# A change to a kernel

A Trainium2 kernel in raw Bass. Each change is traced through the code before it is run; then its result is given, and at the end why.

## The inputs

From the reference program:

~~~python
D_MODEL = 1024
BATCH = 1
SEQ = 256
DEPTH = 2
D_MIX = D_MODEL
HEAD_DIM = 64
RET_HEADS = 4
RET_WIDTH = RET_HEADS * HEAD_DIM
RET_CHUNK = 128
ROPE_BASE = 10000.0
NSA_HEADS = 8
NSA_KV_HEADS = 2
NSA_GROUP = NSA_HEADS // NSA_KV_HEADS
NSA_WIDTH = NSA_HEADS * HEAD_DIM
NSA_KV_WIDTH = NSA_KV_HEADS * HEAD_DIM
CMP_LEN = 32
CMP_STRIDE = 16
SEL_LEN = 64
N_SELECT = 16
WINDOW = 512
NSA_QBLOCK = 64
N_BRANCH = 3
FORCE_SCORE = 1.0e4
LRU_WIDTH = D_MIX - RET_WIDTH - NSA_WIDTH
LRU_BLOCKS = 4
LRU_BLOCK_DIM = LRU_WIDTH // LRU_BLOCKS
CONV_WIDTH = 4
LRU_C = 8.0
DEEPNORM_ALPHA = (2.0 * DEPTH) ** 0.25
DEEPNORM_BETA = (8.0 * DEPTH) ** -0.25
LN_EPS = 1e-5
IN_SIZES = (RET_WIDTH,) * 4 + (NSA_WIDTH,) + (NSA_KV_WIDTH,) * 6 + (NSA_WIDTH, NSA_HEADS * N_BRANCH, LRU_WIDTH, LRU_WIDTH)
D_IN = sum(IN_SIZES)
IN_SPLIT_POINTS = tuple(int(v) for v in np.cumsum(IN_SIZES)[:-1])
DEPTH_2 = 1
GRID_W = 64
CTX_LEN = 256
EPS = 1e-6
MLSTM_HEADS = 4
MLSTM_DH = 128
MLSTM_CHUNK = 128
def setup_inputs(seed=0):
    out = dict(first_inputs(seed))
    for name, value in second_inputs(seed + 1).items():
        if name != "x":
            out[name + "_2"] = value
    return out
def setup_inputs(seed=0):
    import zlib
    import numpy as np
    out = dict(_drawn_inputs(seed))
    spreads = {}
    factors = {'lru_b_a': 8.0,
     'lru_b_x': 8.0,
     'norm_mix_g_2': 3.138,
     'mlstm_norm_g_2': 16.994,
     'attn_q_norm_g_2': 8.0,
     'attn_k_norm_g_2': 8.0,
     'attn_sink_2': 8.0,
     'norm_ffn_g_2': 4.5}
    for name, (base, spread) in spreads.items():
        noise = np.random.default_rng([zlib.crc32(name.encode()), seed]).standard_normal(out[name].shape)
        drawn = base * np.exp(spread * noise) if base else spread * noise
        out[name] = __import__('jax').numpy.asarray(drawn.astype(out[name].dtype))
    for name, factor in factors.items():
        out[name] = (out[name] * factor).astype(out[name].dtype)
    return out
~~~

## The kernel

This version passes the check below. Parts that the changes do not touch are left out, as marked.

~~~python
import concourse.bass as bass
from concourse import mybir
from contextlib import ExitStack
import numpy as np
F32 = mybir.dt.float32
I32 = mybir.dt.int32
U32 = mybir.dt.uint32
ALU = mybir.AluOpType
ACT = mybir.ActivationFunctionType
AX = mybir.AxisListType
P = 128
D = 1024
KC = D // P
S = 256
TT = S // P
DEPTH = 2
HD = 64
# ... lines 18 to 25 left out
MH = 4
# ... lines 27 to 44 left out
C_ID = 0
# ... lines 46 to 51 left out
C_SINB = C_COSB + TT * HD
C_MM = C_SINB + TT * HD
# ... lines 54 to 59 left out
C_END = C_ONE + 1
# ... lines 61 to 64 left out
V_ADA = V_MG + 2
# ... lines 66 to 83 left out
    half = HD // 2
# ... lines 85 to 97 left out
    full = np.full((P, P), NEG)
# ... lines 99 to 114 left out
def view(ap, offset, dims):
    return bass.AP(ap.tensor, ap.offset + offset, [list(ap.ap[0])] + [list(d) for d in dims])
def every(ap, n, axis=1):
# ... lines 118 to 120 left out
def program(nc, a, out):
    ctx = ExitStack()
    sems = {}
    def sem(name):
        if name not in sems:
            sems[name] = ctx.enter_context(nc.semaphore(name))
        return sems[name]
    def sb(name, width, dt=F32):
        return ctx.enter_context(nc.sbuf_tensor(name, [P, width], dt))
    with ctx:
        const = sb("const", C_END)
# ... lines 132 to 134 left out
        hT_all = sb("hT", KC * 512)
# ... lines 136 to 138 left out
        def take_small(n):
            at = used["s"]
            used["s"] += n
            assert used["s"] <= SMALL
            return small[:, at:at + n]
# ... lines 144 to 167 left out
        ident = const[:, C_ID:C_ID + P]
        x3 = x[:, :].rearrange("p (t d) -> p t d", t=TT)
        hT = hT_all[:, :].rearrange("p (k s) -> p k s", k=KC)
# ... lines 171 to 205 left out
        cond = [take(D).rearrange("p (k c) -> p k c", k=4), hT[:, 0:4, 0:S]]
        cond_tmp = [probsT[:, j, :].rearrange("p (k c) -> p k c", k=4) for j in range(2)]
        sq_out = hT[:, 4:8, 0:S]
        used["a"] = 0
        mkT = take(MH * 512).rearrange("p (h s) -> p h s", h=MH)
        mv = take(4 * 512).rearrange("p (t c) -> p t c", t=4)
        akv = take(4 * 256).rearrange("p (t c) -> p t c", t=4)
# ... lines 213 to 219 left out
        rt_b = take(512)
        aq = take(TT * 512).rearrange("p (t c) -> p t c", t=TT)
        probs2 = take(3 * 512).rearrange("p (j c) -> p j c", j=3)
        probs2T = take(2 * 512).rearrange("p (j c) -> p j c", j=2)
        hl = take(TT * D).rearrange("p (t d) -> p t d", t=TT)
        mqT = take(MH * S).rearrange("p (h s) -> p h s", h=MH)
# ... lines 226 to 228 left out
        soft = hl
        softT = arena[:, 9 * D + TT * 512:9 * D + TT * 512 + 2 * D].rearrange("p (j c) -> p j c", j=2)
        aT = take(4 * S).rearrange("p (k s) -> p k s", k=4)
        norm_g = take(512)
        gates = take(8 * 512).rearrange("p (j c) -> p j c", j=8)
        rows_at = used["a"]
# ... lines 235 to 241 stand in the diff
        assert used["a"] <= ARENA
        used["a"] = 9 * D
        h2 = take(TT * D).rearrange("p (t d) -> p t d", t=TT)
        pqT = take(16 * S).rearrange("p (l s) -> p l s", l=16)
        score = take(TT * 16 * NKEY).rearrange("p (t l n) -> p t l n", t=TT, l=16)
        cand = take(TOPK * TOPK)
        hot, hot_b = rt_b[:, 0:TOPK * TOPK], rt_b[:, TOPK * TOPK:2 * TOPK * TOPK]
# ... lines 249 to 270 left out
        pair = ([arena[:, r * 2 * D:(r + 1) * 2 * D] for r in range(3)] + [take(2 * D) for _ in range(3)]
# ... lines 272 to 290 left out
        sub = hT[:, :, 0:S].rearrange("p k (j n) -> p k j n", j=2)
# ... lines 292 to 298 left out
        neg_max = take_small(6 * 2).rearrange("p (j b) -> p j b", j=6)
        sums = take_small(TT * 24).rearrange("p (t h b) -> p t h b", t=TT, h=8)
        gates3 = take_small(TT * 24).rearrange("p (t h b) -> p t h b", t=TT, h=8)
        coef = take_small(4).rearrange("p (g b) -> p g b", g=2)
        coef_c = take_small(8)
        cmax = take_small(8)
        sp4 = take_small(DEPTH * 2)
        hbias = take_small(DEPTH * 4)
        stat = take_small(16)
        stat2 = take_small(16)
        var = take_small(16)
        rstd = take_small(16)
        bn = take_small(12).rearrange("p (j c) -> p j c", j=2)
        mvar = take_small(2)
        half8 = const[:, C_NEGHALF:C_NEGHALF + 8]
        sink = take_small(8)
        negsink = take_small(8)
        qk_g = take_small(2 * HD).rearrange("p (j d) -> p j d", j=2)
        nmA = take_small(TT * 8).rearrange("p (t h) -> p t h", t=TT)
        den = take_small(TT * 8).rearrange("p (t h) -> p t h", t=TT)
# ... lines 319 to 327 stand in the diff
        wg2 = take_small(KC * 16).rearrange("p (k c) -> p k c", k=KC)
        modT = take_small(6 * KC * 2).rearrange("p (m k j) -> p m k j", m=6, k=KC)
        gate_tok = take_small(4 * 16).rearrange("p (t c) -> p t c", t=4)
        lam_a = take_small(4)
        lam_b = take_small(4)
        lam_c = take_small(4)
        lam_d = take_small(4)
        lam_e = take_small(4)
        lam_f = take_small(4)
        sumsq = take_small(8)
# ... lines 338 to 343 left out
        def full(eng, name):
            j = jobs[name]
            eng.wait_ge(bank_full[j.bank], j.nth + 1)
            return psum[j.bank]
        def free(ins, name):
            ins.then_inc(bank_free[jobs[name].bank], 1)
        def taken(eng, name):
            j = jobs[name]
            eng.wait_ge(bank_free[j.bank], j.nth + 1)
        w_full = [sem(f"w_full{s}") for s in range(NW)]
        def width(chunk):
            if chunk[0] == "w1" and chunk[2] == 4:
                return KC * 280
            if chunk[0] == "w2" and chunk[2] == 2:
# ... lines 358 to 370 left out
        def _(pe):
            def job(name, kind="rot"):
                n = count[kind]
                count[kind] += 1
                bank, nth = (n % NBANK, n // NBANK) if kind == "rot" else (NBANK + n % NACC, n // NACC)
                jobs[name] = Done(bank, nth)
                if nth:
                    pe.wait_ge(bank_free[bank], nth)
                return psum[bank]
            def finish(ins, name):
                ins.then_inc(bank_full[jobs[name].bank], 1)
# ... lines 382 to 385 left out
            def w_used(chunk, name):
                chunk_last[chunk] = name
# ... lines 388 to 421 left out
            def transposes(name, blocks):
                bank = job(name)
                for j, blk in enumerate(blocks):
                    rows_in = blk.ap[0][1]
                    cols = blk.ap[-1][1]
                    ins = pe.transpose(bank[0:cols, j * P:j * P + rows_in], blk, ident[0:rows_in, 0:rows_in])
                finish(ins, name)
# ... lines 429 to 705 left out
            def attn_scores(p):
                t, r = rounds[p]
                for g in range(2):
                    half = slice(g * HD, (g + 1) * HD)
                    bank = job(("as", 2 * p + g))
                    finish(pe.matmul(bank[:, :], aqT[half, r, t * P:(t + 1) * P], akT[half, :], start=True, stop=True),
# ... lines 712 to 716 left out
            def attn_values(p):
                t, r = rounds[p]
                if r == 0:
                    job(("ao", t), "acc")
                bank = psum[jobs[("ao", t)].bank]
                for g in range(2):
                    taken(pe, ("aT_", 2 * p + g))
                for s in range(4):
                    for g in range(2):
                        half = slice(g * HD, (g + 1) * HD)
                        ins = pe.matmul(bank[half, r * P:(r + 1) * P], akv[:, s, P + g * HD:P + (g + 1) * HD],
                                        softT[:, p % 2, g * 512 + s * P:g * 512 + (s + 1) * P], start=(s == 0), stop=(s == 3))
                if r == 3:
                    finish(ins, ("ao", t))
            def branch_gate(n):
                c, t, q = n // 4, (n // 2) % 2, n % 2
                w = weights(("w2", 0, 6 + c)).rearrange("p (k c) -> p k c", k=KC)
                project(("gate", n), [hlT[:, k, t * P:(t + 1) * P] for k in range(KC)], w[:, :, q * S:(q + 1) * S], S)
                if n % 4 == 3:
                    w_used(("w2", 0, 6 + c), ("gate", n))
            def branch(name, src, half, t):
# ... lines 738 to 743 stand in the diff
                attn_transposes(p)
                if p + 2 < len(rounds):
                    attn_scores(p + 2)
                if p:
                    attn_values(p - 1)
# ... lines 749 to 777 stand in the diff
                taken(pe, ("mT_", i))
                for s in range(4):
                    ins = pe.matmul(bank[:, h * P:(h + 1) * P], probs2T[:, i % 2, s * P:(s + 1) * P],
# ... lines 781 to 813 stand in the diff
                    transposes(("gT", t, half), [mrg[:, t, (4 * half + j) * P:(4 * half + j + 1) * P] for j in range(4)])
            def out_rows(half, t):
                w = weights(("wo2", 0, half)).rearrange("p (k c) -> p k c", k=KC)
                project(("wo2", half, t), [mrgT[:, k, t * P:(t + 1) * P] for k in range(KC)], w, 512)
                if t:
                    w_used(("wo2", 0, half), ("wo2", half, t))
            def key_scores(t, j):
                bank = job(("ps", t, j))
# ... lines 822 to 825 left out
                finish(ins, ("ps", t, j))
            def first_queries(t):
# ... lines 828 to 832 left out
                bank = job(("pq0", t))
                for b in range(4):
                    ins = project_t(bank, b * P, w, b * P, xT[:, :, t * P:(t + 1) * P], P)
                finish(ins, ("pq0", t))
                for half in range(2):
                    transposes(("h2", t, half), [xT[:, 4 * half + j, t * P:(t + 1) * P] for j in range(4)])
            def queries(c, b):
                w = weights(("pq", 0, c)).rearrange("p (k c) -> p k c", k=KC)
                finish(project_t(job(("pq", c, b)), 0, w, b * P, xT, S), ("pq", c, b))
                if b == 3:
                    w_used(("pq", 0, c), ("pq", c, b))
            def key_scores_of(t, c):
                for b in range(4):
# ... lines 846 to 851 stand in the diff
            merged_transposes(1)
            out_rows(1, 0)
            for half in range(2):
                taken(pe, ("gT", 1, half))
# ... lines 856 to 858 left out
            pe.wait_ge(sem("in_sk"), 16)
# ... lines 860 to 862 left out
            w_used(("pq", 0, 0), ("pq0", 1))
# ... lines 864 to 867 left out
            for t in range(TT):
                sums_of = [job(("pv", t, half), "acc") for half in range(2)]
                for n in range(EH * TOPK):
                    at = t * EH * TOPK + n
                    pe.wait_ge(sem("diag_ready"), at + 1)
                    for half in range(2):
                        ins = pe.matmul(sums_of[half][:, :], diag[:, at % NDIAG, :], v_row[slot_of[at]][:, half * 512:(half + 1) * 512],
                                        start=(n == 0), stop=(n == EH * TOPK - 1), skip_group_check=True)
                        if n == EH * TOPK - 1 and half == 0:
                            finish(ins, ("pv", t, 0))
# ... lines 878 to 887 left out
        def _(sp):
            sp.dma_start(ident, a["const"][:, C_ID:C_ID + P]).then_inc(sem("in_ident"), 16)
            for t in range(TT):
                sp.dma_start(x3[:, t, :], a["x"][t * P:(t + 1) * P, :]).then_inc(sem(f"in_x{t}"), 16)
            for chunk in chunks:
                s, nth = place[chunk]
                if nth:
                    last = chunks[chunks.index(chunk) - NW]
                    if last[0] == "ada":
                        sp.wait_ge(sem("ada_used"), last[2] + 1)
                    else:
                        full(sp, chunk_last[last])
                kind, L, c = chunk
                dst = slot(chunk)
                src = {"cmp": lambda: a["cmp"][L], "w1": lambda: a["w1b"][L] if c == 4 else a["w1"][L, c if c < 4 else c - 1],
# ... lines 903 to 905 left out
                       "br": lambda: a["br"][c], "wo2": lambda: a["wo2"][c], "pq": lambda: a["pq"][c]}[kind]()
                sp.dma_start(dst, src).then_inc(w_full[s], 16)
                if kind == "w1" and c == 3:
                    if L:
                        sp.wait_ge(sem("x_next"), TT * L)
                    for j, name in enumerate(("ln_g", "ln_b")):
                        sp.dma_start(ln_gb[:, j, :], a[name][L:L + 1, :].to_broadcast([P, D])).then_inc(sem("in_ln"), 16)
                    if L == DEPTH - 1:
                        sp.dma_start(hc_x, a["ctx"].rearrange("(t p) d -> p t d", p=P)).then_inc(sem("in_ctx"), 16)
                if chunk == ("w1", 0, 1):
                    sp.dma_start(par[:, :], a["par"]).then_inc(sem("in_const"), 16)
                    sp.dma_start(const[:, P:], a["const"][:, P:]).then_inc(sem("in_const"), 16)
                if chunk == ("w1", 0, 2):
                    sp.dma_start(wg2, a["wg2"]).then_inc(sem("in_small"), 16)
                    sp.dma_start(sink, a["sink"].to_broadcast([P, 8])).then_inc(sem("in_small"), 16)
                    sp.dma_start(qk_g[:, 0, :], a["q_g"].to_broadcast([P, HD])).then_inc(sem("in_small"), 16)
                    sp.dma_start(qk_g[:, 1, :], a["k_g"].to_broadcast([P, HD])).then_inc(sem("in_small"), 16)
# ... lines 923 to 930 stand in the diff
                    sp.dma_start(norm_g, a["norm_g"].to_broadcast([P, 512])).then_inc(sem("in_norm_g"), 16)
            for t in range(TT):
                sp.wait_ge(sem("result"), t + 1)
                sp.dma_start(out[t * P:(t + 1) * P, :], x3[:, t, :]).then_inc(sem("stored"), 16)
            sp.wait_ge(sem("stored"), 16 * TT)
        @block.scalar
        def _(act):
            def link(ins, name, counts={}):
                counts[name] = counts.get(name, 0) + 1
                ins.then_inc(sem(name), 1)
                act.wait_ge(sem(name), counts[name])
            def copy(dst, src, scale=1.0):
                return act.activation(dst, src, ACT.Copy, scale=scale)
# ... lines 944 to 946 left out
            def modulated(name, t, half, shift, j, at):
                bank = full(act, (name, t, half))
                for b in range(4):
                    k = 4 * half + b
                    ins = act.activation(hT[:, k, at + t * P:at + (t + 1) * P], bank[:, b * P:(b + 1) * P], ACT.Identity,
                                         scale=modT[:, shift + 1, k, j:j + 1], bias=modT[:, shift, k, j:j + 1])
                free(ins, (name, t, half))
            def gate_diagonal(m):
                if m == 0:
                    act.wait_ge(sem("ada_bias"), 3)
                for k in range(KC):
                    ins = copy(g_diag[:, k * P:(k + 1) * P], ident, modT[:, 3 * m + 2, k, 0:1])
# ... lines 959 to 977 left out
            def branch_gate(n):
                bank = full(act, ("gate", n))
                free(act.activation(gates[:, n // 2, (n % 2) * S:(n % 2 + 1) * S], bank[:, 0:S], ACT.Tanh, scale=0.5), ("gate", n))
            for L in range(DEPTH):
# ... lines 982 to 985 left out
                if L == 0:
                    act.wait_ge(sem("lam_abs"), 1)
                    act.activation(lam_c, lam_b, ACT.Exp, scale=-1.0).then_inc(sem("lam_exp"), 1)
                    act.wait_ge(sem("in_cond"), 32)
                    for j in range(2):
                        act.activation(cond_tmp[j], cond[j], ACT.Tanh, scale=0.5).then_inc(sem("cond_tanh"), 1)
                    act.wait_ge(sem("lru_pad"), 1)
                for t in range(TT):
                    bank = full(act, ("lxg", L, t))
                    copy(lru_x[:, :, 3 + t * P:3 + (t + 1) * P], bank[:, 0:2 * P].rearrange("p (b s) -> p b s", b=2))
                    act.activation(tanh_buf[:, 0, t * 2 * P:(t + 1) * 2 * P], bank[:, 2 * P:4 * P], ACT.Tanh,
                                   scale=0.5).then_inc(sem("lg_tanh"), 1)
# ... lines 998 to 1002 left out
                for name, dst, col in (("lr", lru_r, 0), ("li", lru_i, 2)):
                    bank = full(act, (name, L))
                    for b in range(2):
                        ins = act.activation(dst[:, b, :], bank[:, b * S:(b + 1) * S], ACT.Tanh, scale=0.5,
                                             bias=hbias[:, L * 4 + col + b:L * 4 + col + b + 1])
# ... lines 1008 to 1012 left out
                if L == DEPTH - 1:
                    act.wait_ge(sem("in_ctx"), 16)
                    for t in range(TT):
                        act.activation(sq_out, hc_x[:, t, :].rearrange("p (k c) -> p k c", k=4), ACT.Square,
                                       accum_out=sumsq[:, t:t + 1]).then_inc(sem("rms_sq"), 1)
# ... lines 1018 to 1024 left out
                act.activation(lru_a, lru_r, ACT.Exp).then_inc(sem("lru_a"), 1)
                act.activation(lru_t, lru_r, ACT.Tanh).then_inc(sem("lru_a"), 1)
                def value_gate(t):
# ... lines 1028 to 1031 left out
                    act.activation(tanh_buf[:, 1 - t, 0:S], bank[:, S:2 * S], ACT.Tanh, scale=0.5).then_inc(sem("rg_tanh"), 1)
# ... lines 1033 to 1036 left out
                for t in range(TT):
                    act.wait_ge(sem("cmp_sub"), TT * L + t + 1)
                    act.activation(cmp_s[:, t, :, :], cmp_s[:, t, :, :], ACT.Exp).then_inc(sem("cmp_probs"), 1)
# ... lines 1040 to 1042 left out
                def exps(p):
                    t, r = rounds[p]
                    nk = (t + 1) * P
                    for g in range(2):
# ... lines 1047 to 1049 left out
                        for b in range(2):
                            ins = act.activation(of_pair(probs, p, g)[:, b * nk:(b + 1) * nk], bank[:, b * nk:(b + 1) * nk],
                                                 ACT.Exp, bias=neg_max[:, i % 6, b:b + 1],
                                                 accum_out=sums[:, t, 4 * g + r, b + 1:b + 2])
                        free(ins, ("ns", L, i))
                def gate_tanh(piece):
                    bank = full(act, ("ng", L, piece))
                    taken(act, ("rvg", L, piece // 2))
                    act.activation(tanh_buf[:, 1 - piece // 2, (piece % 2) * S:(piece % 2 + 1) * S], bank[:, 0:S], ACT.Tanh,
                                   scale=0.5).then_inc(sem("ng_tanh"), 1)
# ... lines 1060 to 1094 left out
            for t in range(TT):
                act.wait_ge(sem("x_next"), TT * (DEPTH - 1) + t + 1)
                act.activation(hl[:, t, :], x3[:, t, :], ACT.Square, accum_out=sumsq[:, 2 + t:3 + t]).then_inc(sem("rms_sq"), 1)
# ... lines 1098 to 1115 left out
            act.activation(rt_a[0:8, :], rt_a[0:8, :], ACT.Exp, scale=-1.0).then_inc(sem("fgate_exp"), 1)
# ... lines 1117 to 1119 left out
            for tt in range(2, 4):
                bank = full(act, ("mv", tt))
                free(copy(mv[:, tt, :], bank[:, :]), ("mv", tt))
            for j in range(2):
                bank = full(act, ("mq", j))
                free(copy(mqT[:, 2 * j:2 * j + 2, :], bank[:, :].rearrange("p (b s) -> p b s", b=2)), ("mq", j))
# ... lines 1126 to 1130 left out
            bank = full(act, ("fc",))
            free(copy(fcol.rearrange("p d t c -> p (d t c)"), bank[:, 0:2 * TT * 8]), ("fc",))
            def attn_exp(p):
                t, r = rounds[p]
                for g in range(2):
# ... lines 1136 to 1138 left out
                    free(act.activation(soft[:, p % 2, g * 512:(g + 1) * 512], bank[:, :], ACT.Exp, bias=nmA[:, t, h:h + 1],
                                        accum_out=den[:, t, h:h + 1]), ("as", 2 * p + g))
                act.wait_ge(sem("sink_sub"), p + 1)
                e = 2 * (p % 4)
                act.activation(es[:, e:e + 2], es[:, e:e + 2], ACT.Exp).then_inc(sem("sink_exp"), 1)
            attn_exp(0)
            attn_exp(1)
            for p in range(len(rounds)):
                bank = full(act, ("aT_", 2 * p))
                free(copy(softT[:, p % 2, 0:512], bank[:, :]), ("aT_", 2 * p))
                if p + 2 < len(rounds):
                    attn_exp(p + 2)
# ... lines 1151 to 1170 stand in the diff
            for t in range(TT):
                bank = full(act, ("gT", t, 0))
                free(copy(mrgT[:, 0:4, t * P:(t + 1) * P], bank[:, :].rearrange("p (j s) -> p j s", j=4)), ("gT", t, 0))
            def x1_squares(t):
                act.wait_ge(sem("x1"), t + 1)
                act.activation(h2[:, t, :], x3[:, t, :], ACT.Square, accum_out=sumsq[:, t:t + 1]).then_inc(sem("rms_sq"), 1)
# ... lines 1177 to 1181 left out
            def choice_exp(head):
                act.wait_ge(sem("top_sub"), head + 1)
                s, e = (head % 2) * TOPK, (head % 2) * 4
                act.activation(bexp[:, s:s + TOPK], best[:, s:s + TOPK], ACT.Exp, bias=esum[:, e:e + 1],
                               accum_out=esum[:, e + 1:e + 2]).then_inc(sem("top_exp"), 1)
# ... lines 1187 to 1232 left out
        def _(dve):
            counts = {}
            def link(ins, name="dve_step"):
                counts[name] = counts.get(name, 0) + 1
                ins.then_inc(sem(name), 1)
                dve.wait_ge(sem(name), counts[name])
            def tt(o, p, q, op):
                return dve.tensor_tensor(o, p, q, op)
            def ts(o, p, s1, op0, s2=None, op1=None):
                if op1 is None:
                    return dve.tensor_scalar(o, p, s1, None, op0)
                return dve.tensor_scalar(o, p, s1, s2, op0, op1)
            def stt(o, p, s, q, op0, op1):
                return dve.scalar_tensor_tensor(o, p, s, q, op0, op1)
# ... lines 1247 to 1291 left out
            def add_bias(m0, m1):
                bias = par[:, V_ADA + m0 * KC:V_ADA + m1 * KC]
# ... lines 1294 to 1317 left out
            def rms_rows(dst, t, ss, squares):
                dve.wait_ge(sem("rms_sq"), squares)
# ... lines 1320 to 1322 left out
            for L in range(DEPTH):
# ... lines 1324 to 1428 left out
                def retention(t):
                    heads = y[:, t, 0:S].rearrange("p (h d) -> p h d", h=4)
                    centred = tmp_a[:, 0:S].rearrange("p (h d) -> p h d", h=4)
                    squares = tmp_b[:, 0:S].rearrange("p (h d) -> p h d", h=4)
# ... lines 1433 to 1562 left out
            for t in range(TT):
# ... lines 1564 to 1575 left out
                link(tt(rt_b.rearrange("p (n a d) -> p n a d", n=8, a=2),
                        q3.rearrange("p n (a d) -> p n a d", a=2)[:, :, ::-1, :],
                        every(sin.rearrange("p (a d) -> p a d", a=2), 8), ALU.mult))
                link(tt(aq[:, t, :].rearrange("p (r g d) -> p g r d", r=4, g=2),
                        rt_a.rearrange("p (g r d) -> p g r d", g=2, r=4),
                        rt_b.rearrange("p (g r d) -> p g r d", g=2, r=4), ALU.add), "aq")
            link(ts(negsink, sink, -1.0, ALU.mult))
            def attn_max(p):
                t, r = rounds[p]
                for g in range(2):
                    h = 4 * g + r
                    bank = full(dve, ("as", 2 * p + g))
                    edge, m = (slice(3 * P, 4 * P), C_TRIL) if t == 0 else (slice(2 * P, 3 * P), C_TRIU)
                    link(tt(bank[:, edge], bank[:, edge], const[:, m:m + P], ALU.add))
                    link(dve.tensor_reduce(stat[:, g:g + 1], bank[:, :], AX.X, ALU.max, negate=True))
                    link(tt(nmA[:, t, h:h + 1], stat[:, g:g + 1], negsink[:, h:h + 1], ALU.min), "attn_max")
                e = 2 * (p % 4)
                link(tt(es[:, e:e + 2], nmA[:, t, r:8:4], sink[:, r:8:4], ALU.add), "sink_sub")
            def attn_scale(p):
# ... lines 1595 to 1598 left out
                e = 2 * (p % 4)
                link(tt(es[:, e:e + 2], es[:, e:e + 2], den[:, t, r:8:4], ALU.add))
                link(dve.reciprocal(es[:, e:e + 2], es[:, e:e + 2]))
                both = soft[:, p % 2, :].rearrange("p (g k) -> p g k", g=2)
                link(tt(both, both, every(es[:, e:e + 2], 512, 2), ALU.mult), "attn_scaled")
# ... lines 1604 to 1609 stand in the diff
            for p in range(len(rounds)):
                bank = full(dve, ("aT_", 2 * p + 1))
                free(dve.tensor_copy(softT[:, p % 2, 512:1024], bank[:, :]), ("aT_", 2 * p + 1))
                if p + 1 < len(rounds):
                    attn_scale(p + 1)
                if p + 2 < len(rounds):
                    attn_max(p + 2)
# ... lines 1617 to 1667 stand in the diff
                free(tt(rt_a.rearrange("p (h d) -> p h d", h=MH), bank[:, :].rearrange("p (h d) -> p h d", h=MH),
                        every(rstd[:, 0:4], MD, 2), ALU.mult), ("mo", t))
                taken(dve, ("mo", t))
                link(stt(rt_a, rt_a, 0.5, norm_g, ALU.mult, ALU.mult))
                taken(dve, ("mog", t))
# ... lines 1673 to 1685 stand in the diff
            def out_rows(half, t):
                c = slice(half * 512, (half + 1) * 512)
                bank = full(dve, ("wo2", half, t))
                free(stt(rt_a, bank[:, :], 0.5, gate_mix[:, c], ALU.mult, ALU.mult), ("wo2", half, t))
# ... lines 1690 to 1695 stand in the diff
            rms_rows(h2, 0, sumsq[:, 0:1], 5)
            modulated("pT", 0, 1, 3, 0, S)
            out_rows(0, 1)
            def step(ins):
                ins.then_inc(sem("choose_step"), 1)
# ... lines 1701 to 1703 left out
            def choose(head, part):
                s, e = head % 2, (head % 2) * 4
                t, h = divmod(head, EH)
                top = best[:, s * TOPK:(s + 1) * TOPK]
                first, second = score[:, t, 2 * h, :], score[:, t, 2 * h + 1, :]
                a8, a16 = slice(0, 8), slice(8, TOPK)
                b8, b16 = slice(TOPK, TOPK + 8), slice(TOPK + 8, 2 * TOPK)
# ... lines 1711 to 1717 left out
                elif part == 1:
                    step(dve.max_index(topi[:, a8], tops[:, a8], first))
                    step(dve.match_replace(work_a, tops[:, a8], first, -3e38))
                elif part == 2:
                    step(dve.max_index(topi[:, b8], tops[:, b8], second))
                    step(dve.match_replace(work_b, tops[:, b8], second, -3e38))
                elif part == 3:
# ... lines 1725 to 1735 left out
                elif part == 7:
                    step(dve.match_replace(work, top[:, a8], cand, -3e38))
                    step(dve.max_index(bpos[:, a8], top[:, a8], cand))
                    ts(esum[:, e:e + 1], top[:, 0:1], -1.0, ALU.mult).then_inc(sem("top_neg"), 1)
# ... lines 1740 to 1761 left out
                else:
                    stt(idx[:, s * TOPK:(s + 1) * TOPK], sel1, float(NKEY), sel2, ALU.mult, ALU.add).then_inc(sem("idx_ready"), 1)
# ... lines 1764 to 1769 left out
            def weigh(head):
# ... lines 1771 to 1779 left out
                for r in range(TOPK):
# ... lines 1781 to 1784 left out
                    dve.tensor_tensor_reduce(out=u_row[slot_r], in0=u_row[slot_r], in1=h2[:, t, :], scale=1.0, scalar=0.0, op0=ALU.mult,
                                             op1=ALU.add, accum_out=dots[:, s * TOPK + r:s * TOPK + r + 1]).then_inc(sem("dots"), 1)
# ... lines 1787 to 1799 left out
                    stt(g_in[:, two], g_sq[:, two], GELU_C, hd, ALU.add, ALU.mult).then_inc(sem("gelu_in"), 1)
# ... lines 1801 to 1804 left out
                    stt(wcur[:, four], g_tanh[:, two], 1.0, g_dot[:, two], ALU.add, ALU.mult).then_inc(sem("w_ready"), 1)
# ... lines 1806 to 1830 left out
        def _(pool):
# ... lines 1832 to 1863 left out
def layout(i):
# ... lines 1865 to 1906 left out
    mq, mk, mv, mo, mg, aq, ak, av, gm, ga = [np.arange(p, q) for p, q in zip(at[:-1], at[1:])]
# ... lines 1908 to 1931 left out
~~~

## The check

Each version is built for the chip and then run in the instruction-level simulator with its race detector on. The run must end, and the outputs must be finite and agree with the reference within bounds. A version can fail by a data race, a semaphore race, a deadlock, NaN or inf, wrong values, a read of memory that it has not written, or a refusal by the build. The simulator fills memory that was never written with NaN and refuses most reads of bytes that still belong to an earlier tile.

## Change 1, to the kernel above

~~~diff
--- before.py
+++ after.py
@@ -235,7 +235,8 @@
         take(8 * 512)
         rows = [arena[0:8, rows_at + j * 512:rows_at + (j + 1) * 512] for j in range(8)]
         m_lat = aqT.rearrange("p r s -> p (r s)").rearrange("p (t c) -> p t c", t=TT)
-        dw = hl.rearrange("p t (j c) -> p (t j) c", j=2)
+        dw = [hT[:, 2 * j:2 * j + 2, 0:S] for j in range(4)], [hl[:, j // 2, (j % 2) * 512:(j % 2 + 1) * 512].rearrange(
+            "p (a c) -> p a c", a=2) for j in range(4)]
         mT = mkT[:, 0:2, :].rearrange("p a (b s) -> p (a b) s", b=2)
         mrg = arena[:, rows_at:rows_at + 2 * D].rearrange("p (t d) -> p t d", t=TT)
         mrgT = arena[:, rows_at + 2 * D:rows_at + 4 * D].rearrange("p (k s) -> p k s", k=KC)
@@ -319,9 +320,9 @@
         es = take_small(8)
         fcol = take_small(2 * TT * 8).rearrange("p (d t c) -> p d t c", d=2, t=TT)
         mu = take_small(4)
-        negmu = take_small(4)
-        flo_in = take_small(4)
-        flo_e = take_small(4)
+        negmu_of = [take_small(4) for _ in range(2)]
+        flo_in_of = [take_small(4) for _ in range(2)]
+        flo_e_of = [take_small(4) for _ in range(2)]
         mden = take_small(4)
         mabs = take_small(4)
         mrec = take_small(4)
@@ -738,6 +739,17 @@
                 wb = weights(("br", 0, half)).rearrange("p (k c) -> p k c", k=KC)
                 k0 = 0 if name == "bm" else 4
                 project((name, half, t), [src[:, k, t * P:(t + 1) * P] for k in range(4)], wb[:, k0:k0 + 4, :], 512)
+            def key_rows(h):
+                for d in range(2):
+                    c = d * 4 + h
+                    bank = job(("G", d, h))
+                    finish(pe.matmul(bank[:, :], ident[0:8, c:c + 1].to_broadcast([8, P]), rows[5 + d],
+                                     start=True, stop=True), ("G", d, h))
+            def mlstm_scores(h):
+                for t in range(TT):
+                    bank = job(("qk", h, t))
+                    finish(pe.matmul(bank[:, :], mqT[:, h, t * P:(t + 1) * P], mkT[:, h, :], start=True, stop=True),
+                           ("qk", h, t))
             attn_scores(0)
             attn_scores(1)
             for p in range(len(rounds)):
@@ -749,29 +761,33 @@
                 if 1 <= p < 7:
                     branch_gate(2 * p - 2)
                     branch_gate(2 * p - 1)
+                if p == 6:
+                    for n in range(4):
+                        taken(pe, ("mkc", n))
+                        taken(pe, ("mvc", 4 + n))
+                    for j in range(2):
+                        taken(pe, ("mkl", j))
+                        taken(pe, ("mv", 2 + j))
+                        taken(pe, ("mq", j))
+                    key_rows(0)
+                if p == 7:
+                    mlstm_scores(0)
+                    key_rows(1)
+            branch_gate(12)
             attn_values(len(rounds) - 1)
-            for n in range(4):
-                taken(pe, ("mkc", n))
-                taken(pe, ("mvc", 4 + n))
-            for j in range(2):
-                taken(pe, ("mkl", j))
-                taken(pe, ("mv", 2 + j))
-                taken(pe, ("mq", j))
-            def key_rows(h):
-                for d in range(2):
-                    c = d * 4 + h
-                    bank = job(("G", d, h))
-                    finish(pe.matmul(bank[:, :], ident[0:8, c:c + 1].to_broadcast([8, P]), rows[5 + d],
-                                     start=True, stop=True), ("G", d, h))
-            def mlstm_scores(h):
-                for t in range(TT):
-                    bank = job(("qk", h, t))
-                    finish(pe.matmul(bank[:, :], mqT[:, h, t * P:(t + 1) * P], mkT[:, h, :], start=True, stop=True),
-                           ("qk", h, t))
+            def between(n):
+                if n < 4:
+                    branch_gate(12 + n)
+                elif n < 8:
+                    if n == 4:
+                        for t in range(TT):
+                            taken(pe, ("ao", t))
+                    branch("ba", aT, (n - 4) // 2, n % 2)
+            def mlstm_transposes(i):
+                pe.wait_ge(sem("mlstm_s"), i + 1)
+                transposes(("mT_", i), [probs2[:, i % 2, j * P:(j + 1) * P] for j in range(4)])
             def mlstm_values(i):
                 h, t = mitems[i]
-                pe.wait_ge(sem("mlstm_s"), i + 1)
-                transposes(("mT_", i), [probs2[:, i % 2, j * P:(j + 1) * P] for j in range(4)])
                 if h == 0:
                     job(("mo", t), "acc")
                 bank = psum[jobs[("mo", t)].bank]
@@ -781,33 +797,27 @@
                                     mv[:, s, h * P:(h + 1) * P], start=(s == 0), stop=(s == 3))
                 if h == MH - 1:
                     finish(ins, ("mo", t))
-            key_rows(0)
-            mlstm_scores(0)
             for h in range(MH):
-                if h + 1 < MH:
-                    key_rows(h + 1)
                 for t in range(TT):
                     i = TT * h + t
-                    if i < 4:
-                        branch_gate(12 + i)
-                    else:
-                        if i == 4:
-                            taken(pe, ("ao", 0))
-                            taken(pe, ("ao", 1))
-                        branch("ba", aT, (i - 4) // 2, i % 2)
+                    mlstm_transposes(i)
+                    between(i + 1)
                     mlstm_values(i)
-                if h + 1 < MH:
-                    mlstm_scores(h + 1)
-            for t in range(TT):
+                    if t == 0 and h + 1 < MH:
+                        mlstm_scores(h + 1)
+                if h + 2 < MH:
+                    key_rows(h + 2)
+            def latent_transposes(t):
                 pe.wait_ge(sem("m_lat"), t + 1)
                 transposes(("mT", t), [m_lat[:, t, j * P:(j + 1) * P] for j in range(4)])
-            for t in range(TT):
-                taken(pe, ("mT", t))
-            for t in range(TT):
-                for half in range(2):
-                    branch("bm", mT, half, t)
-            for half in range(2):
-                w_used(("br", 0, half), ("bm", half, 1))
+            latent_transposes(0)
+            taken(pe, ("mT", 0))
+            branch("bm", mT, 0, 0)
+            branch("bm", mT, 1, 0)
+            latent_transposes(1)
+            taken(pe, ("mT", 1))
+            branch("bm", mT, 0, 1)
+            w_used(("br", 0, 0), ("bm", 0, 1))
             def merged_transposes(t):
                 for half in range(2):
                     pe.wait_ge(sem("mrg"), 2 * t + half + 1)
@@ -846,6 +856,8 @@
                     taken(pe, ("pq", c, b))
                 key_scores(t, c)
             merged_transposes(0)
+            branch("bm", mT, 1, 1)
+            w_used(("br", 0, 1), ("bm", 1, 1))
             for half in range(2):
                 taken(pe, ("gT", 0, half))
             out_rows(0, 0)
@@ -923,8 +935,8 @@
                     for j in range(2):
                         sp.dma_start(cond[j], a["cond"][j:j + 1, :].to_broadcast([P, D]).rearrange("p (k c) -> p k c", k=4)
                                      ).then_inc(sem("in_cond"), 16)
-                if chunk == ("br", 0, 0):
-                    full(sp, ("akv", 1))
+                if chunk == ("wo2", 0, 0):
+                    full(sp, ("mo", 1))
                     sp.dma_start(hT[:, :, 0:S], a["sk"].rearrange("p (k c) -> p k c", k=KC)).then_inc(sem("in_sk"), 16)
                 if chunk == ("w2", 0, 3):
                     sp.wait_ge(sem("x_next"), TT * DEPTH)
@@ -1151,20 +1163,30 @@
                 if 1 <= p < 7:
                     branch_gate(2 * p - 2)
                     branch_gate(2 * p - 1)
-            for h in range(MH):
+            def mlstm_weights(h):
                 act.wait_ge(sem("mlstm_mu"), h + 1)
                 for j in range(4):
-                    act.activation(dw[:, j, :], dw[:, j, :], ACT.Exp, bias=negmu[:, j:j + 1]).then_inc(sem("mlstm_w"), 1)
-                act.activation(flo_e, flo_in, ACT.Exp).then_inc(sem("mlstm_w"), 1)
+                    act.activation(dw[h % 2][j], dw[h % 2][j], ACT.Exp, bias=negmu_of[h % 2][:, j:j + 1]).then_inc(sem("mlstm_w"), 1)
+                act.activation(flo_e_of[h % 2], flo_in_of[h % 2], ACT.Exp).then_inc(sem("mlstm_w"), 1)
+            def squares(t):
+                bank = full(act, ("mo", t))
+                act.activation(dw[1][t], bank[:, :].rearrange("p (a c) -> p a c", a=2), ACT.Square).then_inc(sem("mlstm_sq"), 1)
+            mlstm_weights(0)
+            branch_gate(12)
+            for h in range(MH):
+                if h == 0:
+                    mlstm_weights(1)
                 for t in range(TT):
                     i = TT * h + t
-                    if i < 4:
-                        branch_gate(12 + i)
                     bank = full(act, ("mT_", i))
                     free(copy(probs2T[:, i % 2, :], bank[:, :]), ("mT_", i))
-            for t in range(TT):
-                bank = full(act, ("mo", t))
-                act.activation(dw[:, t, :], bank[:, :], ACT.Square).then_inc(sem("mlstm_sq"), 1)
+                    if i < 3:
+                        branch_gate(13 + i)
+                    if i == 6:
+                        squares(0)
+                if h + 2 < MH:
+                    mlstm_weights(h + 2)
+            squares(1)
             for t in range(TT):
                 bank = full(act, ("mT", t))
                 free(copy(mT[:, :, t * P:(t + 1) * P], bank[:, :].rearrange("p (j s) -> p j s", j=4)), ("mT", t))
@@ -1604,6 +1626,22 @@
             def attn_out(t):
                 bank = full(dve, ("ao", t))
                 free(dve.tensor_copy(aT[:, :, t * P:(t + 1) * P], bank[:, :].rearrange("p (r s) -> p r s", r=4)), ("ao", t))
+            def row_maxima(h):
+                negmu, flo_in = negmu_of[h % 2], flo_in_of[h % 2]
+                for d in range(2):
+                    bank = full(dve, ("G", d, h))
+                    for t in range(TT):
+                        m = C_MM + (d * TT + t) * 512
+                        j = d * TT + t
+                        ins = dve.tensor_tensor_reduce(out=dw[h % 2][j], in0=bank[:, :].rearrange("p (a c) -> p a c", a=2),
+                                                       in1=const[:, m:m + 512].rearrange("p (a c) -> p a c", a=2), scale=1.0,
+                                                       scalar=0.0, op0=ALU.add, op1=ALU.max, accum_out=mu[:, j:j + 1])
+                    free(ins, ("G", d, h))
+                    taken(dve, ("G", d, h))
+                link(ts(negmu, mu, -1.0, ALU.mult))
+                ft = view(fcol, h, [[TT * 8 + 4, 2], [8, TT]])
+                link(stt(flo_in.rearrange("p (d t) -> p d t", d=2), ft, -1.0, negmu.rearrange("p (d t) -> p d t", d=2),
+                         ALU.mult, ALU.add), "mlstm_mu")
             attn_max(0)
             attn_max(1)
             attn_scale(0)
@@ -1617,51 +1655,20 @@
                 modulation(8 + p // 2, (2 * (p % 2), 2 * (p % 2) + 1))
                 if p == 4:
                     attn_out(0)
+                if p == 6:
+                    taken(dve, ("fc",))
+                    row_maxima(0)
+            row_maxima(1)
             attn_out(1)
             add_bias(3, 5)
             gain(4, V_GFFN, "ffn_gain")
-            taken(dve, ("fc",))
-            for h in range(MH):
-                for d in range(2):
-                    bank = full(dve, ("G", d, h))
-                    for t in range(TT):
-                        m = C_MM + (d * TT + t) * 512
-                        j = d * TT + t
-                        ins = dve.tensor_tensor_reduce(out=dw[:, j, :], in0=bank[:, :], in1=const[:, m:m + 512], scale=1.0,
-                                                       scalar=0.0, op0=ALU.add, op1=ALU.max, accum_out=mu[:, j:j + 1])
-                    free(ins, ("G", d, h))
-                    taken(dve, ("G", d, h))
-                link(ts(negmu, mu, -1.0, ALU.mult))
-                ft = view(fcol, h, [[TT * 8 + 4, 2], [8, TT]])
-                link(stt(flo_in.rearrange("p (d t) -> p d t", d=2), ft, -1.0, negmu.rearrange("p (d t) -> p d t", d=2),
-                         ALU.mult, ALU.add), "mlstm_mu")
-                dve.wait_ge(sem("mlstm_w"), 5 * (h + 1))
-                for t in range(TT):
-                    bank = full(dve, ("qk", h, t))
-                    for d in range(2):
-                        j = d * TT + t
-                        ins = dve.tensor_tensor_reduce(out=dw[:, j, :], in0=bank[:, :], in1=dw[:, j, :], scale=1.0,
-                                                       scalar=0.0, op0=ALU.mult, op1=ALU.add, accum_out=mden[:, j:j + 1])
-                    free(ins, ("qk", h, t))
-                    taken(dve, ("qk", h, t))
-                link(stt(mabs, mden, -1.0, mden, ALU.mult, ALU.max))
-                link(tt(mabs, mabs, flo_e, ALU.max))
-                link(dve.reciprocal(mrec, mabs))
-                for t in range(TT):
-                    i = TT * h + t
-                    if i >= 2:
-                        full(dve, ("mT_", i - 2))
-                    link(ts(probs2[:, i % 2, :], dw[:, t, :], mrec[:, t:t + 1], ALU.mult))
-                    link(stt(probs2[:, i % 2, :], dw[:, TT + t, :], mrec[:, TT + t:TT + t + 1], probs2[:, i % 2, :],
-                             ALU.mult, ALU.add), "mlstm_s")
-                    if i >= 4:
-                        half = (i - 4) // 2
-                        bank = full(dve, ("ba", half, t))
-                        free(stt(mrg[:, t, half * 512:(half + 1) * 512], gates[:, half * 4 + 2 + t, :], 1.0, bank[:, :],
-                                 ALU.add, ALU.mult), ("ba", half, t))
-            for t in range(TT):
+            def split(ap):
+                return ap.rearrange("p (a c) -> p a c", a=2)
+            def latent(t):
                 dve.wait_ge(sem("mlstm_sq"), t + 1)
-                link(dve.tensor_reduce(stat[:, 0:4], dw[:, t, :].rearrange("p (h d) -> p h d", h=MH), AX.X, ALU.add))
+                for a in range(2):
+                    ins = dve.tensor_reduce(stat[:, 2 * a:2 * a + 2], dw[1][t][:, a, :].rearrange("p (h d) -> p h d", h=2), AX.X, ALU.add)
+                link(ins)
                 link(ts(var[:, 0:4], stat[:, 0:4], 1.0 / MD, ALU.mult, EPS_RMS, ALU.add))
                 inverse_root(4)
                 bank = full(dve, ("mo", t))
@@ -1673,13 +1680,48 @@
                 if t == 0:
                     dve.wait_ge(sem("in_norm_g"), 16)
                 link(stt(m_lat[:, t, :], mo_t[:, t, :], 1.0, rt_a, ALU.add, ALU.mult), "m_lat")
-            for t in range(TT):
-                for half in range(2):
-                    c = slice(half * 512, (half + 1) * 512)
-                    bank = full(dve, ("bm", half, t))
-                    free(stt(rt_b, gates[:, half * 4 + t, :], 1.0, bank[:, :], ALU.add, ALU.mult), ("bm", half, t))
-                    taken(dve, ("bm", half, t))
-                    link(tt(mrg[:, t, c], mrg[:, t, c], rt_b, ALU.add), "mrg")
+            def branch_a(n):
+                half, t = divmod(n, 2)
+                bank = full(dve, ("ba", half, t))
+                free(stt(mrg[:, t, half * 512:(half + 1) * 512], gates[:, half * 4 + 2 + t, :], 1.0, bank[:, :],
+                         ALU.add, ALU.mult), ("ba", half, t))
+            for h in range(MH):
+                w = dw[h % 2]
+                dve.wait_ge(sem("mlstm_w"), 5 * (h + 1))
+                for t in range(TT):
+                    bank = full(dve, ("qk", h, t))
+                    for d in range(2):
+                        j = d * TT + t
+                        ins = dve.tensor_tensor_reduce(out=w[j], in0=split(bank[:, :]), in1=w[j], scale=1.0,
+                                                       scalar=0.0, op0=ALU.mult, op1=ALU.add, accum_out=mden[:, j:j + 1])
+                    free(ins, ("qk", h, t))
+                    taken(dve, ("qk", h, t))
+                link(stt(mabs, mden, -1.0, mden, ALU.mult, ALU.max))
+                link(tt(mabs, mabs, flo_e_of[h % 2], ALU.max))
+                link(dve.reciprocal(mrec, mabs))
+                for t in range(TT):
+                    i = TT * h + t
+                    if i >= 2:
+                        full(dve, ("mT_", i - 2))
+                    link(ts(split(probs2[:, i % 2, :]), w[t], mrec[:, t:t + 1], ALU.mult))
+                    link(stt(split(probs2[:, i % 2, :]), w[TT + t], mrec[:, TT + t:TT + t + 1], split(probs2[:, i % 2, :]),
+                             ALU.mult, ALU.add), "mlstm_s")
+                    if i in (4, 5, 6):
+                        branch_a(i - 4)
+                if h + 2 < MH:
+                    row_maxima(h + 2)
+            latent(0)
+            branch_a(3)
+            latent(1)
+            def merge(half, t):
+                c = slice(half * 512, (half + 1) * 512)
+                bank = full(dve, ("bm", half, t))
+                free(stt(rt_b, gates[:, half * 4 + t, :], 1.0, bank[:, :], ALU.add, ALU.mult), ("bm", half, t))
+                taken(dve, ("bm", half, t))
+                link(tt(mrg[:, t, c], mrg[:, t, c], rt_b, ALU.add), "mrg")
+            merge(0, 0)
+            merge(1, 0)
+            merge(0, 1)
             def merged(t):
                 bank = full(dve, ("gT", t, 1))
                 free(dve.tensor_copy(mrgT[:, 4:8, t * P:(t + 1) * P], bank[:, :].rearrange("p (j s) -> p j s", j=4)), ("gT", t, 1))
@@ -1690,6 +1732,7 @@
                 taken(dve, ("wo2", half, t))
                 link(tt(x3[:, t, c], x3[:, t, c], rt_a, ALU.add), "x1" if half else "dve_step")
             merged(0)
+            merge(1, 1)
             out_rows(0, 0)
             merged(1)
             out_rows(1, 0)
~~~

### Trace

1. Inventory, in diff order.
- `dw` becomes two sets of four [P,2,256] views: `dw[0]` in `hT[:, :, 0:S]`, `dw[1]` in `hl`.
- `negmu`, `flo_in`, `flo_e` are doubled (12 more columns of `small`).
- PE: `key_rows` and `mlstm_scores` are defined earlier. `key_rows(0)` moves to p=6; `mlstm_scores(0)` and `key_rows(1)` move to p=7. `between`, split transposes/values and latent/`bm` jobs are reordered, with `bm(1,1)` after `merged_transposes(0)`.
- SP: the `sk` load moves from chunk `br 0` to `wo2 0` and waits on `("mo", 1)`.
- ACT: `mlstm_weights(h)` runs ahead; `squares` uses `dw[1][t]`, with t=0 at i=6.
- DVE: `row_maxima`, `latent`, `branch_a`, `merge` are reordered.

2. Shapes. `hT[:, 2*j:2*j+2, 0:S]` is [P,2,256] with step 512, and the `hl` views split 512 into 2×256. Bank and mask are split with the same `a=2`, so element order agrees. In `latent`, `dw[1][t][:, a, :]` holds 256 columns, or heads 2a and 2a+1 at 128 each. They go to `stat[:, 2a:2a+2]`, filling all four. `tensor_tensor_reduce` has one PSUM input at most and fp32 throughout. Its accumulator must now cover two free dims; the Trainium skill does not give that instruction's rule, which leaves a small doubt. `SMALL` is on a left-out line; growth is 48 bytes per partition.

3. Does `dw[0]` overwrite a live part of `hT`? The old code let the `sk` DMA overwrite exactly these columns once `("akv", 1)` was full, so other users had ended by then. DVE first writes there in `row_maxima(0)` after `full(dve, ("G", 0, 0))`. PE issues that matmul at p=6, after the akv projections, and the Trainium skill's TensorE page says matmuls complete in program order. `modulated("pT", ..., S)` writes columns from 256 on. No overlap.

4. Does `dw[1]` trample `soft`, since `soft = hl`? `row_maxima(1)` waits for `G(0,1)`, issued at p=7 after `attn_transposes(7)`, the last reader of `soft`. `attn_scale(7)` ran on DVE at p=6. Of `hT` and `hl`, `row_maxima(0)` writes only `hT`. Closed by the G wait.

5. `softT` occupies 9D+1024 to 9D+3072 and may share bytes with `probs2`. The first `probs2` write is on DVE at h=0, after `attn_out(1)`, which waits for `ao 1`, finished inside `attn_values(7)`. ACT's first `probs2T` copy waits for `mT_0`, also later on PE.

6. Double buffers. h=0: `mlstm_mu` 1 → ACT gives `mlstm_w` 5 → DVE reads `dw[0]` and `flo_e_of[0]`, links, then `row_maxima(2)` rewrites set 0 and `mu`. ACT `mlstm_weights(2)` waits for `mlstm_mu` 3. h=1: `mlstm_w` 10, then `row_maxima(3)` on set 1. h=3: `mlstm_w` 20, no further maxima. `row_maxima(0)` and `(1)` share `mu`, but the `negmu` link lies between them. Each overwrite has its wait.

7. `squares(0)` writes `dw[1][0]` while DVE may be in item 7. DVE then reads `w[1]` and `w[3]`. Item 6 read `w[0]` before `mlstm_s` 7, which PE awaited for `mT_6`, which ACT awaited. `squares(1)` follows `mT_7`, hence `mlstm_s` 8. Safe.

8. Rotating banks. `NBANK` is left out; number PE jobs from `aT_12`: 0,1 aT; 2,3 gate10/11; 4,5 G h0; 6,7 aT14/15; 8,9 qk h0; 10,11 G h1; 12 gate12; 13 mT0; 14 gate13; 15,16 qk h1; 17 mT1; 18 gate14; 19,20 G h2; 21 mT2; 22 gate15; 23,24 qk h2; 25 mT3; 26 ba00; 27,28 G h3; 29 mT4; 30 ba01; 31,32 qk h3; 33 mT5; 34 ba10; 35 mT6; 36 ba11; 37 mT7. With six banks (two accumulators of eight), job k needs job k−6 freed. Job 10 needs G00, freed at DVE p=6. Job 12 needs aT14, freed by ACT. Job 14 needs qk00, freed before `mlstm_s` 1. Job 20 needs gate13, which ACT reads after `mT_0`. Job 32 needs ba00, freed by `branch_a(0)` at item 4. Job 36 needs ba01, from item 5. None waits on a later PE job.

9. Would fewer banks lock? With four, gate12 would need qk00 freed, while DVE first sits in `attn_out(1)`, needing `attn_values(7)` behind gate12: a cycle. For gate12, five gives aT15, no cycle there. The count is unseen; `neg_max` cycling by `i % 6` hints at six, but does not prove it. This remains the doubt.

10. Engine orders around it. DVE p=6 does `attn_scale(7)` before `row_maxima(0)`, so PE's p=7 transposes are not starved. ACT: weights 0, gate12, weights 1, mT0, gate13, mT1, gate14, weights 2, mT2, gate15, mT3, weights 3: the same order as PE's production. `mlstm_weights(1)` waits for `mlstm_mu` 2, from `row_maxima(1)`, which needs nothing from ACT past p=7. Accumulator `mo 1` can reuse `ao 1` after `attn_out(1)`.

11. Operands of the early G and qk. The `taken` waits on mkc, mvc, mkl, mv, mq moved with them to p=6, ahead of `key_rows(0)`. ACT issues mv, mq and fc copies before `attn_exp(0)`. DVE takes `fc` before `row_maxima(0)`. Row producers are left out, and nothing printed at the old site waited for rows. `rows[5]`, `rows[6]` lie in the `mrgT` half, not in `mrg`, so `branch_a` spares them.

12. Tail. `mT` overlays `mkT`, but `latent_transposes(0)` follows every `mlstm_scores`. Jobs: 38 mT0, 39 bm00, 40 bm10, 41 mT1, 42 bm01, 43,44 gT0, 45 bm11. Job 40 needs ba10, freed at item 6; 42 needs ba11, freed by `branch_a(3)` before `latent(1)`; 45 needs bm00. The `mrg` counts are (0,0)=1, (1,0)=2, (0,1)=3, (1,1)=4, matching `2 * t + half + 1`. DVE's `merged(0)` then `merge(1, 1)` matches PE's gT0 then bm11.

13. The moved `sk` load: `mo 1` full implies `mlstm_s` 8, after DVE's last `dw[0]` reads at items 4 and 5. ACT's writes there ended before `mlstm_w` 15. PE reads `sub` only after `in_sk`. Before mo 1, PE uses gate chunks and `br`, not anything evidently behind `wo2 0`. The twelve 512-wide ada pieces end at `modulation(11)`, in the loop. `br 1` is now marked used by bm(1,1), and its replacement waits for that name.

14. Forecast: no fault is established in the printed lines. The riskiest new access is `row_maxima(1)` writing `hl` over `soft`; `full(dve, ("G", d, h))`, with PE's p=7 order, closes it. Remaining risk is a cycle through an unseen bank or chunk order. A pass is expected.

Verdict before the run: it passes the check (chance of passing: 84 in 100).

### Result

The version passed the check. It also gave the right result on a Trainium2 chip.

## Why change 1 passed

A near version failed with a data race:

~~~text
RaceCondition: Single-core race (core 0)
WRITE(hT) without proper synchronization with prior op READ(hT) which is DVE instruction #745, but this WRITE is only synchronized with DVE instructions through #744. The current op is SDMA packets on HWDGE queue of SP (qSPDynamicHW) engines 0,1,2,3,4,5,6,7,8,9,10,11,12,13,14,15 (#64 on engine 0).
Prior Instruction I-6848 : DVE TensorReduce wait:S[mlstm_sq]>=1 out=[dt.float32@small_set+140:[[900, 128], [1, 2]]] in=[dt.float32@hT_set:[[4096, 128], [128, 2], [1, 128]]] op=AluOpType.add axis=AxisListType.X 
[cut]
~~~

From that version to this one:

~~~diff
--- before.py
+++ after.py
@@ -1171,5 +1171,5 @@
             def squares(t):
                 bank = full(act, ("mo", t))
-                act.activation(dw[0][t], bank[:, :].rearrange("p (a c) -> p a c", a=2), ACT.Square).then_inc(sem("mlstm_sq"), 1)
+                act.activation(dw[1][t], bank[:, :].rearrange("p (a c) -> p a c", a=2), ACT.Square).then_inc(sem("mlstm_sq"), 1)
             mlstm_weights(0)
             branch_gate(12)
@@ -1668,5 +1668,5 @@
                 dve.wait_ge(sem("mlstm_sq"), t + 1)
                 for a in range(2):
-                    ins = dve.tensor_reduce(stat[:, 2 * a:2 * a + 2], dw[0][t][:, a, :].rearrange("p (h d) -> p h d", h=2), AX.X, ALU.add)
+                    ins = dve.tensor_reduce(stat[:, 2 * a:2 * a + 2], dw[1][t][:, a, :].rearrange("p (h d) -> p h d", h=2), AX.X, ALU.add)
                 link(ins)
                 link(ts(var[:, 0:4], stat[:, 0:4], 1.0 / MD, ALU.mult, EPS_RMS, ALU.add))
~~~

The place that could most easily have broken is the moved `sk` load. It overwrites `hT[:, :, 0:S]`, which now also holds `dw[0]`, and its printed wait is `full(sp, ("mo", 1))`.

That wait covers every use of `dw[0]`. The last readers are items 4 and 5 (h=2). `("mo", 1)` is finished by `mlstm_values(7)`, after PE has waited for `mlstm_s` 8, which DVE raises after those reads. ACT's last writes there ended before `mlstm_w` 15.

`latent` runs after `mlstm_s` 8, so nothing in the load's wait covers it. It is safe because `squares` writes `dw[1][t]` and `latent` reads `dw[1][t]`, both in `hl`.

The near version used `dw[0]` in both lines. Its message names the DMA's WRITE(hT) against DVE #745, a TensorReduce waiting for `mlstm_sq` >= 1. That is the a=0 reduce of `latent(0)`. The write is ordered only through #744, likely the item 7 instruction that raises `mlstm_s` to 8.

The deciding rule, from the message and the code, is that a DMA overwriting a buffer last read by another engine's compute instruction, as by DVE here, must wait for something raised after that last reader. A finished `mo 1` is only the input of `squares(1)`, and it says nothing about whether DVE has read the result of either square.

The trace in hindsight. The forecast was right. Step 13 decided it: "`mo 1` full implies `mlstm_s` 8, after DVE's last `dw[0]` reads at items 4 and 5", together with step 1's note that `squares` uses `dw[1][t]`. Step 7 ordered those squares in `hl`. The job numbers 0 to 45 and the six-bank reuse recount correctly.

Step 14 named `row_maxima(1)` over `soft` as riskiest; that access is closed, but the near failure lay at the `sk` load. Steps 8 and 9 rested on an unseen `NBANK`, and steps 2, 11 and 13 partly on left-out lines (`SMALL`, row producers, chunk order). The result settles these doubts for this version: space, the two-dimensional accumulator form, and no deadlock. It does not reveal `NBANK`.

To carry over. When a DMA load into a shared buffer is moved behind a new wait, list every later user of those bytes, scratch uses by another name included, and check that the awaited event follows the last reader rather than merely supplying that reader's input.
